# A change to a kernel

A Trainium2 kernel in raw Bass. Each change is traced through the code before it is run; then its result is given, and at the end why.

## The inputs

From the reference program:

~~~python
D_MODEL = 1024
BATCH = 1
SEQ = 1024
DEPTH = 1
DEC_BATCH = 8
DEC_SEQ = 4
PAST_LEN = 1024
PAGE_SIZE = 128
A_HEADS = 8
A_HEAD_DIM = 64
A_ROT_DIM = A_HEAD_DIM // 4
A_PATTERNS = ((128, 1), (512, 4), (2048, 16))
A_MAX_WINDOW = 2048
A_WIDTH = A_HEADS * A_HEAD_DIM
B_HEADS = 8
B_NOPE_DIM = 64
B_ROPE_DIM = 32
B_V_DIM = 64
B_Q_LORA = 384
B_KV_LORA = 256
D_FF = 4 * D_MODEL
PLE_DIM = 256
ROPE_THETA = 500000.0
RMS_EPS = 1e-6
Q_BLOCK = 128
IN_SPLITS = (A_WIDTH, A_WIDTH, A_WIDTH, B_Q_LORA, B_KV_LORA, B_ROPE_DIM, D_MODEL, D_MODEL)
D_IN = sum(IN_SPLITS)
kernel_name = 'hybrid_dilated_mla_decoder_step'
_drawn_inputs = setup_inputs
def setup_inputs(seed: int = 0) -> dict:
    key = jax.random.key(seed)
    ks = jax.random.split(key, 26)
    n_pages = PAST_LEN // PAGE_SIZE
    n_used = DEC_BATCH * n_pages
    n_phys = (5 * n_used + 3) // 4
    wb = min(A_MAX_WINDOW, PAST_LEN)
    f32 = jnp.float32
    def nrm(k, shape, scale=1.0):
        return jax.random.normal(k, shape, f32) * scale
    def gain(k, shape):
        return 1.0 + 0.05 * jax.random.normal(k, shape, f32)
    page_table = jax.random.permutation(ks[6], n_phys)[:n_used].reshape(DEC_BATCH, n_pages).astype(jnp.int32)
    return {
        'x_prompt': nrm(ks[0], (BATCH, SEQ, D_MODEL)),
        'x_sample': nrm(ks[1], (DEC_BATCH, DEC_SEQ, D_MODEL)),
        'cache_win_k': nrm(ks[2], (DEPTH, DEC_BATCH, wb, A_HEADS, A_HEAD_DIM)),
        'cache_win_v': nrm(ks[3], (DEPTH, DEC_BATCH, wb, A_HEADS, A_HEAD_DIM)),
        'cache_ckv': nrm(ks[4], (DEPTH, n_phys, PAGE_SIZE, B_KV_LORA)),
        'cache_kpe': nrm(ks[5], (DEPTH, n_phys, PAGE_SIZE, B_ROPE_DIM)),
        'page_table': page_table,
        'p_prompt': nrm(ks[7], (DEPTH, BATCH, SEQ, PLE_DIM)),
        'p_sample': nrm(ks[8], (DEPTH, DEC_BATCH, DEC_SEQ, PLE_DIM)),
        'g_mix': gain(ks[9], (DEPTH, D_MODEL)),
        'w_in': nrm(ks[10], (DEPTH, D_MODEL, D_IN), D_MODEL ** -0.5),
        'g_q': gain(ks[11], (DEPTH, B_Q_LORA)),
        'w_uq': nrm(ks[12], (DEPTH, B_Q_LORA, B_HEADS * (B_NOPE_DIM + B_ROPE_DIM)), B_Q_LORA ** -0.5),
        'g_kv': gain(ks[13], (DEPTH, B_KV_LORA)),
        'w_uk': nrm(ks[14], (DEPTH, B_KV_LORA, B_HEADS, B_NOPE_DIM), B_KV_LORA ** -0.5),
        'w_uv': nrm(ks[15], (DEPTH, B_KV_LORA, B_HEADS, B_V_DIM), B_KV_LORA ** -0.5),
        'w_oa': nrm(ks[16], (DEPTH, A_WIDTH, D_MODEL), A_WIDTH ** -0.5),
        'w_ob': nrm(ks[17], (DEPTH, B_HEADS * B_V_DIM, D_MODEL), (B_HEADS * B_V_DIM) ** -0.5),
        'w_o': nrm(ks[18], (DEPTH, D_MODEL, D_MODEL), D_MODEL ** -0.5),
        'g_ffn': gain(ks[19], (DEPTH, D_MODEL)),
        'w_up': nrm(ks[20], (DEPTH, D_MODEL, D_FF), D_MODEL ** -0.5),
        'w_down': nrm(ks[21], (DEPTH, D_FF, D_MODEL), D_FF ** -0.5),
        'g_ple': gain(ks[22], (DEPTH, D_MODEL)),
        'w_ple_gate': nrm(ks[23], (DEPTH, D_MODEL, D_MODEL), D_MODEL ** -0.5),
        'w_ple': nrm(ks[24], (DEPTH, PLE_DIM, D_MODEL), PLE_DIM ** -0.5),
        'g_final': gain(ks[25], (D_MODEL,)),
    }
def setup_inputs(seed=0):
    import zlib
    import numpy as np
    out = dict(_drawn_inputs(seed))
    spreads = {}
    factors = {'cache_kpe': 3.624, 'g_q': 8.0, 'g_ple': 22.136}
    for name, (base, spread) in spreads.items():
        noise = np.random.default_rng([zlib.crc32(name.encode()), seed]).standard_normal(out[name].shape)
        drawn = base * np.exp(spread * noise) if base else spread * noise
        out[name] = __import__('jax').numpy.asarray(drawn.astype(out[name].dtype))
    for name, factor in factors.items():
        out[name] = (out[name] * factor).astype(out[name].dtype)
    return out
~~~

## The kernel

This version passes the check below. Parts that the changes do not touch are left out, as marked.

~~~python
import itertools
from contextlib import ExitStack
import numpy as np
import concourse.bass as bass
from concourse import mybir
F32 = mybir.dt.float32
F32R = mybir.dt.float32r
I32 = mybir.dt.int32
ALU = mybir.AluOpType
ACT = mybir.ActivationFunctionType
P = 128
D = 1024
SEQ = 1024
NSEQ, TDEC = 8, 4
NS = NSEQ * TDEC
T = SEQ + NS
NT = SEQ // P + 1
ROWS = [P] * (NT - 1) + [NS]
NCH = 3
CH = T // NCH
# ... lines 21 to 25 left out
BH = E + RD
# ... lines 27 to 44 left out
R2 = R1 + 2 * KD * T * BYTES
RW = R2 + 2 * KD * T * BYTES
RX = RW + 6 * KD * P * BYTES
RM = RX + KD * T * BYTES
# ... lines 49 to 59 left out
class Program:
    def __init__(self, nc, io):
# ... lines 62 to 97 left out
        self.y_prompt = io["y_prompt"]
        self.y_sample = io["y_sample"]
# ... lines 100 to 107 left out
def build(nc, io):
    with ExitStack() as ctx:
# ... lines 110 to 115 left out
        g.bank = ctx.enter_context(nc.psum_tensor("bank", [P, 8, 512], F32))
        dram = lambda name, shape: nc.dram_tensor(name, shape, F32, kind="Internal").ap()
        g.xt_d = dram("xt_d", (P, KD, T))
        g.p_t_d = dram("p_t_d", (P, 2, T))
        g.gate_d = dram("gate_d", (2, KD, P, T))
        g.q_d = dram("q_d", (T, H * E))
        g.k_d = dram("k_d", (T, H * E))
        g.v_d = dram("v_d", (T, H * E))
# ... lines 124 to 128 left out
        g.rstd_bc = room("rstd_bc", [P, T])
# ... lines 130 to 132 left out
        g.sq = room("tail_square", [P, CH])
        g.root = room("lat_root", [P, 2, NT])
        g.w_loaded = [ctx.enter_context(nc.semaphore(f"w_loaded{j}")) for j in range(2)]
        g.w_hi, g.w_split, g.full, g.free = (
            ctx.enter_context(nc.semaphore(n)) for n in ("w_hi", "w_split", "full", "free"))
# ... lines 138 to 140 left out
        g.h_hi = room("h_hi", [P, KD, T], F32R)
        g.h_lo = room("h_lo", [P, KD, T], F32R)
# ... lines 143 to 147 left out
        g.qb_t = room("qb_t", [P, H, T])
# ... lines 149 to 153 left out
        g.ckv_t = room("ckv_t", [P, 2, T])
# ... lines 155 to 168 left out
        g.o_hi = room("o_hi", [P, KD, T], F32R)
        g.o_lo = room("o_lo", [P, KD, T], F32R)
# ... lines 171 to 191 left out
def project_natural(g):
# ... lines 193 to 226 left out
    (consts, x_squared, tr, t_copied, hg_ready, hi_done, lo_done, stat_ready, rstd_ready, diag_ready, bc_full,
     bc_got, gain_in, gain_t, set_up, got_gain, p_full, p_got, rstd8_set) = map(g.sem, (
         "consts", "x_squared", "tr", "t_copied", "hg_ready", "hi_done", "lo_done", "stat_ready", "rstd_ready",
         "diag_ready", "bc_full", "bc_got", "gain_in", "gain_t", "set_up", "got_gain", "p_full", "p_got", "rstd8_set"))
# ... lines 231 to 252 left out
    with nc.Block() as block:
        @block.sync
        def _(sp):
            def load_x(t):
# ... lines 257 to 260 left out
                sp.dma_start(x_nat[:ROWS[t], t % 3, :], src).then_inc(x_in[t % 3], 16)
            def load_p(t):
# ... lines 263 to 265 left out
                sp.dma_start(p_nat[:ROWS[t], t % 2, :], src).then_inc(p_in[t % 2], 16)
# ... lines 267 to 276 left out
            for n, gain in enumerate((g.g_mix, g.g_ffn, g.g_ple, g.g_final)):
# ... lines 278 to 285 left out
            for t in range(NT):
                sp.wait_ge(t_copied, 2 * t + 2)
                toks = slice(t * P, t * P + ROWS[t])
                sp.dma_start(g.xt_d[:, :, toks], x_t[:, t % 2, :, :ROWS[t]]).then_inc(x_out[t % 2], 16)
# ... lines 290 to 300 left out
            for t in range(NT):
                sp.wait_ge(p_got, t + 1)
                toks = slice(t * P, t * P + ROWS[t])
                sp.dma_start(g.p_t_d[:, :, toks], p_t[:, t % 2, :, :ROWS[t]]).then_inc(p_out[t % 2], 16)
# ... lines 305 to 313 left out
            for t in range(NT):
                r = ROWS[t]
                sp.wait_ge(normed, t + 1)
                sp.wait_ge(turned, t + 1)
                for out, new, part in ((g.ckv_prompt, g.ckv_sample, slice(0, KL)), (g.kpe_prompt, g.kpe_sample, slice(KL, KL + RD))):
                    dst = out[0, 0, t * P:(t + 1) * P, :] if t < NT - 1 else new[0].rearrange("n t c -> (n t) c")
                    sp.dma_start(dst, g.ckv[:r, t, part]).then_inc(lat_out, 16)
# ... lines 321 to 325 left out
        def _(pool):
            for n in range(2 * NT):
                t, half = divmod(n, 2)
                pool.wait_ge(hi_done, n + 1)
                where = (slice(None), slice(4 * half, 4 * half + 4), slice(t * P, t * P + ROWS[t]))
                pool.tensor_tensor(g.h_lo[where], hg[:, n % 2, :, :ROWS[t]], g.h_hi[where].bitcast(F32),
# ... lines 332 to 349 left out
        def _(pe):
            def turn_x(t):
                pe.wait_ge(x_in[t % 3], 16 * (t // 3 + 1))
                for half in range(2):
# ... lines 354 to 356 left out
                    for k in range(4):
                        at = (4 * half + k) * P
                        last = pe.transpose(g.bank[:, 4 + n % 2, k * P:k * P + ROWS[t]],
                                            x_nat[:ROWS[t], t % 3, at:at + P], g.ident[:ROWS[t], :ROWS[t]])
                    last.then_inc(tr, 1)
            def product(s):
# ... lines 363 to 370 left out
                toks = slice(t * P, t * P + ROWS[t])
                out = g.bank[:ROWS[t], s % 4, :n]
# ... lines 373 to 390 left out
            for t in range(NT):
                r = ROWS[t]
# ... lines 393 to 396 left out
                if t >= 6:
                    pe.wait_ge(bc_got, 1)
# ... lines 399 to 412 left out
        def _(act):
# ... lines 414 to 423 left out
            def take(s):
                b, t = steps[s]
                r, n = ROWS[t], BLK_COLS[b][1]
# ... lines 427 to 457 left out
            for t in range(NT):
# ... lines 459 to 461 left out
                act.activation(square[:ROWS[t], :], x_nat[:ROWS[t], t % 3, :], ACT.Square,
                               accum_out=stat[:ROWS[t], t:t + 1]).then_inc(x_squared, 1)
                for half in range(2):
                    n = 2 * t + half
                    act.wait_ge(hg_ready, n + 1)
                    act.activation(g.h_hi[:, 4 * half:4 * half + 4, t * P:t * P + ROWS[t]], hg[:, n % 2, :, :ROWS[t]],
# ... lines 468 to 473 left out
            for s in range(NT - 4, 5 * NT):
# ... lines 475 to 482 left out
                if 2 * NT <= s < 3 * NT:
                    t = s - 2 * NT
                    for which, (x, w) in enumerate(((g.cq, QL), (g.ckv, KL))):
                        if t or which:
                            act.wait_ge(squared, 2 * t + which)
                        act.activation(lat_square[:ROWS[t], :w], x[:ROWS[t], t, :w], ACT.Square,
                                       accum_out=lat_stat[:ROWS[t], which, t:t + 1]).then_inc(squared, 1)
        @block.vector
        def _(dve):
# ... lines 492 to 497 left out
            for t in range(NT):
                for half in range(2):
                    n = 2 * t + half
                    r = ROWS[t]
# ... lines 502 to 517 left out
            for t in range(NT):
                r = ROWS[t]
# ... lines 520 to 522 left out
                if t % 3 == 2:
                    dve.wait_ge(bc_full, t + 1)
                    at, w = (t - 2) * P, 2 * P + r
                    dve.tensor_copy(g.rstd_bc[:, at:at + w], g.bank[:, 6 + t // 3 % 2, :w]).then_inc(bc_got, 1)
# ... lines 527 to 534 left out
            for m, (b, t) in enumerate(stored):
                if b == 4:
                    break
                r = ROWS[t]
# ... lines 539 to 565 left out
def multiply_chunk(pe, g, bank, j, c, ks, act_hi, act_lo, signal=1):
    out = g.bank[:, bank, :CH]
    cols = slice(c * CH, (c + 1) * CH)
    for n, (kw, ka) in enumerate(ks):
# ... lines 570 to 584 left out
def in_pairs(eng, n, body, peel=True):
# ... lines 586 to 589 left out
def first(i):
    return isinstance(i, int) and i == 0
START = [3 + 11 * s // 2 for s in range(NSEQ)]
TURNS = SK + 2
def samples_at(n):
    return [(s, n - at) for s, at in enumerate(START) if 0 <= n - at <= 6]
def project_gates(g):
    nc = g.nc
    room = Room(nc, g.gate_split_at + KD * 512 * BYTES, g.room_kept)
    scaled = room("gt_scaled", [P, 2, CH])
    gate = room("gate_out", [P, 2, T])
# ... lines 601 to 629 left out
    dst = g.gate_d.rearrange("a k p t -> (a k) p t")
# ... lines 631 to 633 left out
    before = lambda n, odd: len(range(odd, n, 2))
# ... lines 635 to 659 left out
    with nc.Block() as block:
# ... lines 661 to 789 left out
        def _(dve):
# ... lines 791 to 828 left out
            for n in range(n_chunks):
# ... lines 830 to 833 left out
                dve.tensor_tensor(scaled[:, n % 2, :], g.bank[:, c, :CH], g.rstd_bc[:, c * CH:(c + 1) * CH], ALU.mult).then_inc(g.free, 1)
# ... lines 835 to 849 left out
        def _(act):
# ... lines 851 to 855 left out
            for n in range(n_chunks):
# ... lines 857 to 861 left out
                act.activation(gate[:, j, c * CH:(c + 1) * CH], scaled[:, n % 2, :], ACT.Sigmoid).then_inc(gate_ready, 1)
                if c == NCH - 1:
                    act.wait_ge(gate_ready, n + 1)
                    act.dma_start(dst[m], gate[:, j, :]).then_inc(gate_out[j], 16)
# ... lines 866 to 873 left out
def load_latent_weights(g, sp):
    for k in range(3):
        src = g.w_uq[0, k * P:(k + 1) * P, :].rearrange("p (a two e) -> p a two e", two=2, e=BH)
        dst = g.w_uq_sb[:, k, :].rearrange("p (a e) -> p a e", e=2 * BH)
        sp.dma_start(dst[:, :, :BH], src[:, :, 0, :]).then_inc(g.l_in, 16)
        sp.dma_start(dst[:, :, BH:BH + RD], src[:, :, 1, E:]).then_inc(g.l_in, 16)
        sp.dma_start(dst[:, :, BH + RD:], src[:, :, 1, :E]).then_inc(g.l_in, 16)
# ... lines 881 to 886 left out
QW = 2 * E + 3 * RD
# ... lines 888 to 893 left out
def project_latents(g):
# ... lines 895 to 915 left out
    with nc.Block() as block:
# ... lines 917 to 923 left out
        def _(pool):
            pool.memset(q_nat[:, :, :].rearrange("p b (a e) -> p b a e", e=QW)[:, :, :, BH:P], 0.0).then_inc(clear, 1)
            for t in range(NT):
                r = ROWS[t]
# ... lines 928 to 950 left out
        def _(pe):
            def turn_queries_latent(t):
                r = ROWS[t]
# ... lines 954 to 958 left out
            def turn_keys_latent(t):
                r = ROWS[t]
# ... lines 961 to 970 left out
            def queries(t):
                r = ROWS[t]
# ... lines 973 to 987 left out
            def turn_queries(t):
                r = ROWS[t]
# ... lines 990 to 1058 left out
        def _(act):
            def high_query_weights(k):
                act.activation(uq_hi[:, k, :], g.w_uq_sb[:, k, :], ACT.Copy).then_inc(uq_hi_s, 1)
            def high_latents(t):
                r = ROWS[t]
# ... lines 1064 to 1072 left out
            def turned_out(t):
                r = ROWS[t]
# ... lines 1075 to 1085 left out
            for t in range(NT):
                r = ROWS[t]
                if t + 1 < NT:
                    high_latents(t + 1)
                for half in range(2):
# ... lines 1091 to 1096 left out
                    dst = q_nat[:r, t % 2, :].rearrange("p (a e) -> p a e", e=QW)[:, 2 * half:2 * half + 2, :]
                    src = g.bank[:r, n % 4, :QL].rearrange("p (a e) -> p a e", a=2)
                    act.activation(dst[:, :, :BH], src[:, :, :BH], ACT.Copy, scale=root_q[:r, t:t + 1])
                    act.activation(dst[:, :, P:], src[:, :, BH:], ACT.Copy, scale=root_q[:r, t:t + 1]).then_inc(qg, 1)
# ... lines 1101 to 1113 left out
        def _(dve):
# ... lines 1115 to 1117 left out
            def scale_latents(t):
                r = ROWS[t]
# ... lines 1120 to 1124 left out
            def take_keys(t):
                r = ROWS[t]
# ... lines 1127 to 1136 left out
            def rotate_queries(t):
                r = ROWS[t]
# ... lines 1139 to 1184 left out
def attend_latent(g, ahead):
# ... lines 1186 to 1191 left out
    prob_t = Room(nc, R1, R1 + H // 2 * T * BYTES)("latent_prob_t", [P, 2, 2, NT - 1, P])
# ... lines 1193 to 1360 left out
def attend_window(g, window):
# ... lines 1362 to 1382 left out
    with nc.Block() as block:
# ... lines 1384 to 1404 left out
        def _(pe):
# ... lines 1406 to 1430 left out
            def transposes(s):
                pair, i = steps[s]
                for side in range(2):
# ... lines 1434 to 1436 left out
                    for n, (what, at) in enumerate(turned(i)):
                        last = pe.transpose(g.bank[:, 4 + side, n * P:(n + 1) * P], prob[:, side, s % 3, at:at + P], g.ident[:, :])
                    last.then_inc(t_full, 1)
            def values(s):
# ... lines 1441 to 1449 left out
                for n, (what, c) in enumerate(blocks):
# ... lines 1451 to 1481 left out
        def _(dve):
# ... lines 1483 to 1509 left out
            for s in range(N):
                if s == N // 2:
                    late = (slice(None), slice(0, H // 2), slice(SEQ, T))
# ... lines 1513 to 1545 left out
class CachedPages:
# ... lines 1547 to 1549 left out
    def __init__(self, g):
# ... lines 1551 to 1554 left out
        low = Room(nc, R1 + KD * T * BYTES, R1 + (KD + H // 2) * T * BYTES)
# ... lines 1556 to 1562 left out
        for b in range(2):
            at = g.ckv_t_at + b * T * BYTES
# ... lines 1565 to 1568 left out
        at = s * NPAGE + n
# ... lines 1570 to 1591 left out
def load_cached_window(sp, cache, s, dst, arrived):
    far = cache[0, s, 0:PAST // 2].rearrange("(m r) h e -> m r (h e)", r=16)
    for r in range(4):
        sp.dma_start(dst[32 * r:32 * r + 32, 0, :], far[:, r, :]).then_inc(arrived, 16)
    sp.dma_start(dst[:, 1:, :], cache[0, s, PAST // 2:].rearrange("(a p) h e -> p a (h e)", p=P)).then_inc(arrived, 16)
def attend_latent_sample(g, ahead, window):
# ... lines 1598 to 1600 left out
    room = Room(nc, R1, R1 + H // 2 * T * BYTES)
# ... lines 1602 to 1653 left out
    with nc.Block() as block:
# ... lines 1655 to 1824 left out
        def _(dve):
# ... lines 1826 to 1859 left out
            take_keys(dve.tensor_copy, dve, 7, 1)
            take_result(0)
            largest(1)
            for m in (1, 3):
                take_window(dve.tensor_copy, dve, m)
            invert(1)
            take_probs(dve.tensor_copy, dve, 1, 1)
            take_new(1)
            take_window(dve.tensor_copy, dve, 5)
            take_values(1)
            take_window(dve.tensor_copy, dve, 7)
            take_result(1)
            take_window(dve.tensor_copy, dve, 9)
            dve.wait_ge(uv_full, 1)
            for odd in range(2):
                lo = E * odd
                src = g.bank[lo:lo + E, odd, :P].rearrange("p (a c) -> p a c", a=4)
                place = (slice(lo, lo + E), slice(H // 2, H), slice(SEQ, T))
                dve.tensor_copy(g.o_hi[place], src).then_inc(o_hi_s, 1)
                dve.wait_ge(o_hi_s, odd + 1)
                dve.tensor_tensor(g.o_lo[place], src, g.o_hi[place].bitcast(F32), ALU.subtract)
            for m in (11, 13, 15):
                take_window(dve.tensor_copy, dve, m)
HALF = T // 2
CW = HALF // 2
NP = FF // (2 * P)
Q = 4 * P
PRODUCTS = ("p1", "p2", "p6", "p5", "p7", "p3", "p4")
DOWN = ("d0", "d1", "d2", "d3")
TOKENS = {"p1": 0, "p7": 1, "p6": 2, "p3": 3, "p5": 4, "p2": 5, "p4": 6}
LAST = NP - 1
LATE = (0, 1, 3, 2)
LATE_HIGHS = (0, 1, 3, (5, 0), 2, (6, 0), (6, 1), (5, 1))
# ... lines 1893 to 1899 stand in the diff
TAKES = {True: ("c22+x", "c21+p3", "c22+p5", "c22f", "c21+p5", "c21f", "c12+x", "c12f", "c11+p2", "c11f"),
         False: ("c11+p2", "c11f", "c22+x", "c22f", "c21+z", "c21f", "c12f")}
SUMS = {True: ("t3", "t1", "t2", "t4"), False: ("t1", "t2", "t3", "t4")}
def program_of_products():
    order = [(0, name) for name in ("p1", "p7", "p6", "p3", "p5", "p4", "p2")]
    for i in range(1, LAST):
        order += [(i, name) for name in PRODUCTS[:2] + DOWN + PRODUCTS[2:]]
    order += [(LAST, name) for name in PRODUCTS[:2] + ("d0",) + PRODUCTS[2:]]
    return order + [(LAST, "d1"), (NP, "d0"), (LAST, "d2"), (NP, "d1"), (LAST, "d3"), (NP, "d2"), (NP, "d3")]
ORDER = program_of_products()
ENTRY = {key: n for n, key in enumerate(ORDER)}
ENDS = list(itertools.accumulate(6 if name in DOWN else 1 for _, name in ORDER))
DONE = dict(zip(ORDER, ENDS))
ENDS_OF_CHUNKS = 6 * sum(name in DOWN for _, name in ORDER)
CHUNK = dict(zip(ORDER, itertools.accumulate([0] + [6 if name in DOWN else 0 for _, name in ORDER[:-1]])))
def bank_of(i, name):
    if i == 0:
        return {"p1": 0, "p6": 0, "p4": 0, "p7": 2, "p3": 2, "p5": 4, "p2": 6}[name]
    x = 2 * (i % 2)
    return {"p1": x, "p6": x, "p7": x, "p4": x, "p2": 2 - x, "p5": 4, "p3": 4}[name]
def loads_of(n):
    if n >= 4:
        quad = "w21" if n == 4 else "w22"
        return [(i, quad) for i in range(NP)] + [(NP, "d2" if n == 4 else "d3")]
    j = n % 2
    own, downs = ("w11", "w12")[j], ("d0", "d2") if j == 0 else ("d1", "d3")
    keys = []
    for i in range(NP + 1):
        if i == NP:
            keys += [(NP, ("d0", "d1")[j])] if n >= 2 else []
        elif i % 2 == n // 2:
            keys.append((i, own))
# ... lines 1932 to 1934 left out
QUAD = {key: (n, at) for n in range(6) for at, key in enumerate(loads_of(n))}
# ... lines 1936 to 1953 left out
def run_tail(g):
# ... lines 1955 to 1957 left out
    g.hg, g.tmp = room("f_hg", [P, 2, CH]), room("f_tmp", [P, 2, CH])
    g.gate_in_sb = room("f_gates", [P, 2, 2, CH])
    g.stat, g.root = room("f_stat", [P, NT]), room("y_root", [P, NT])
    room = Room(nc, R2, RW)
    z = (room("z_hi", [P, KD, T], F32R), room("z_lo", [P, KD, T], F32R))
# ... lines 1963 to 1970 left out
    g.a = [(high("a_hi", [P, 2, T], F32R), high("a_lo", [P, 2, T], F32R))]
    room = Room(nc, R2)
    g.a.append((room("a2_hi", [P, 2, T], F32R), room("a2_lo", [P, 2, T], F32R)))
    room = Room(nc, RM)
    g.c = {name: room(name, [P, HALF]) for name in C_NAMES}
    g.squares_of = Room(nc, RM + KD * P * BYTES)("h3_squares", [P, T])
# ... lines 1977 to 1984 left out
    h3 = g.h3 = (room("h3_hi", [P, KD, T], F32R), room("h3_lo", [P, KD, T], F32R))
    room = Room(nc, R2 + NT * P * BYTES)
    g.total = room("final_total", [P, T])
    g.sig = room("ple_sig", [P, 2, CH])
    g.ple_tmp = room("ple_tmp", [P, 2, CH])
    room = Room(nc, R2 + 4 * T * BYTES, R2 + 12 * T * BYTES)
# ... lines 1991 to 1993 left out
    g.p_hi = room("p_hi", [P, 2, T], F32R)
    g.p_t = Room(nc, room.next)("p_t_sb", [P, 2, T])
    g.p_lo = room("p_lo", [P, 2, T], F32R)
    ple_stage = g.ple_stage = Room(nc, RM)("w_stage_ple", [P, 2, KD, P])
    g.ple_hg = Room(nc, RM + 4 * HALF * BYTES)("ple_hg", [P, 2, CH])
    ple_split = g.ple_w = Room(nc, RW, RX)("wu_ple", [P, 2, 3, KD, P], F32R)
    g.x = Room(nc, RX, RM)("x_res", [P, KD, T])
    near, far = Room(nc, R2 + 12 * T * BYTES, RW)("y_near", [P, 4, D]), Room(nc, R1, R2)("y_far", [P, NT - 4, D])
    g.y = [near[:, t, :] if t < 4 else far[:, t - 4, :] for t in range(NT)]
    (g.hg_s, g.hi_s, g.lo_s, g.sq_s, g.acc_s, g.clear_s, g.x_in, g.sum_s, g.stat_s, g.mean_s, g.root_s,
     g.diag_s, g.bc_s, g.bc_got, g.p_in, g.wp_in, g.p_hi_s, g.p_lo_s, g.wp_lo_s, g.sig_s, g.px_s, g.pdone_s, g.y_full) = map(g.sem, (
# ... lines 2005 to 2015 left out
    y_out = [g.sem(f"y_out{j}") for j in range(3)]
    g.parts = 0
    g.squares = 3 * NCH * KD
    g.steps = []
    merge = Step(g, "merge", None, (g.o_hi, g.o_lo), z, per_unit=6)
    out = g.out_step = Step(g, "residual", g.w_o[0], z)
    ple = Step(g, "ple", g.w_ple_gate[0], h3, per_unit=6)
    with nc.Block() as block:
        @block.sync
        def _(sp):
            for st in (merge, out):
                def pair(i, st=st):
                    for j in range(2):
                        sp.wait_ge(g.w_split, i * 2 + st.unit + j - 1)
                        if st.kind == "merge":
                            load_merge_unit(sp, g, i * 2 + j, j)
                            load_residual(sp, g, i * 2 + j - 2)
                        else:
                            sp.dma_start(g.w_stage[:, j], columns(st.w, i * 2 + j)).then_inc(g.w_loaded[j], 16)
                with sp.Fori(1 if st.kind == "merge" else 0, KD // 2) as i:
                    pair(i)
                if st.kind == "merge":
                    for k in range(KD - 2, KD):
                        load_residual(sp, g, k)
            load_mlp(sp, g)
            sp.wait_ge(g.m_done, DONE[LAST, "p4"])
            sp.dma_start(g.wp[:, :, :], g.w_ple[0].rearrange("(k p) c -> p k c", p=P)).then_inc(g.wp_in, 16)
            sp.dma_start(g.p_t[:, :, :], g.p_t_d).then_inc(g.p_in, 16)
            sp.wait_ge(g.a_lo_s, 4 * NP)
            sp.dma_start(ple_stage[:, 0], columns(ple.w, 0)).then_inc(g.w_loaded[0], 16)
            sp.wait_ge(g.acc_s, 2 * NCH * KD)
            sp.dma_start(ple_stage[:, 1], columns(ple.w, 1)).then_inc(g.w_loaded[1], 16)
            with sp.Fori(1, KD // 2) as i:
                for j in range(2):
# ... lines 2050 to 2058 stand in the diff
        @block.gpsimd
        def _(pool):
            def merge_pair(i, st=merge):
                for j in range(2):
                    if not first(i):
                        pool.wait_ge(g.w_loaded[j], (i * 2 + st.turn + 2) * 16)
                        pool.wait_ge(g.full, i * (2 * st.per_unit) + st.chunk - (st.per_unit if j == 0 else 0))
                        split_weights(pool, g, j, i * 2 + st.unit + j + 1)
                    if j == 1:
                        low_parts(pool, g, st, i, 0)
                    elif not first(i):
                        low_parts(pool, g, st, i - 1, 1)
            in_pairs(pool, KD, merge_pair)
            for i in range(KD // 2):
                for j in range(2):
                    low_of_weights(pool, g, j, 2 * i + j)
                    if j == 1:
                        low_of_unit(pool, g, 2 * i)
                    elif i:
                        low_of_unit(pool, g, 2 * i - 1)
                    else:
                        low_parts(pool, g, merge, KD // 2 - 1, 1)
            split_mlp(pool, g)
            split_last(pool, g, ple_stage, ple_split, ple.unit)
            pool.wait_ge(g.stat_s, 4)
            inverse_root(pool, g, g.stat[:, :], g.stat[:, :], 1.0 / D, g.mean_s, 2, g.root_s)
            low_of_gate(pool, g, 1)
            with pool.Fori(1, KD // 2) as i:
                for j in range(2):
                    pool.wait_ge(g.w_loaded[j], (i + ple.turn + 1) * 16)
                    pool.wait_ge(g.full, i * (2 * ple.per_unit) + ple.chunk - (ple.per_unit if j == 0 else 0))
                    split_ple(pool, g, ple_stage, ple_split, j, i * 2 + ple.unit + j + 1)
            for n, tiles in enumerate((slice(0, EARLY), slice(EARLY, NT))):
# ... lines 2092 to 2094 left out
        def _(pe):
            for st in (merge, out):
                def pair(i, st=st):
                    for j in range(2):
                        pe.wait_ge(g.w_split, i * 2 + st.unit + j + 1)
                        for n in range(st.per_unit):
                            c, half = (n // 2, n % 2) if st.kind == "merge" else (n, 0)
                            if first(i) and j == 0 and st.prev and half == 0:
                                pe.wait_ge(g.lo_s, st.part - 2 + c)
                            pe.wait_ge(g.free, i * (2 * st.per_unit) + st.chunk + st.per_unit * j + n - 5)
                            ks = [(4 * half + k, 4 * half + k) for k in range(4)] if st.kind == "merge" else [(k, k) for k in range(KD)]
                            signal = 1
                            if st.kind == "merge" and first(i) and j == 0 and n < 4:
                                if half == 1:
                                    continue
                                signal = 2
                            multiply_chunk(pe, g, (st.per_unit * j + n) % 6, j, c, ks, *st.act, signal=signal)
                in_pairs(pe, KD, pair)
            multiply_mlp(pe, g)
            for m in range(KD - 2):
                embed_unit(pe, g, ple, m)
            embed_last_pair(pe, g, ple)
            write_products(pe, g)
        @block.vector
        def _(dve):
            dve.memset(g.rstd_bc[:, :], 0.0).then_inc(g.clear_s, 1)
            dve.memset(g.stat[:, :], float(D)).then_inc(g.stat_s, 1)
            in_pairs(dve, KD, lambda i: take_merge(dve, g, merge, i))
            dve.wait_ge(g.x_in, 16 * KD)
            dve.wait_ge(g.clear_s, 1)
            for m in range(KD):
                take_output_unit(dve, g, m)
            accumulate_mlp(dve, g)
            dve.wait_ge(g.m_done, ENDS[-1])
# ... lines 2129 to 2136 stand in the diff
            with dve.Fori(1, KD // 2 - 1) as i:
                take_embedding(dve, g, ple, i)
            take_embedding(dve, g, ple, KD // 2 - 1, BY_CHUNK)
            take_y(g, dve, Y_DVE[0])
            dve.wait_ge(g.sum_s, 4)
            dve.tensor_copy(g.stat[:, EARLY:NT - 1], g.bank[:, 7, EARLY:NT - 1])
            dve.tensor_copy(g.stat[:NS, NT - 1:], g.bank[:NS, 7, NT - 1:NT]).then_inc(g.stat_s, 1)
            for t in Y_DVE[1:]:
                take_y(g, dve, t)
        @block.scalar
        def _(act):
            for q in range(2):
                load_gates(act, g, 0, q)
            def merge_pair(i, last=False):
                for q in range(6):
                    act.wait_ge(g.hg_s, i * 6 + merge.part + q + 1)
                    act.activation(chunk_of(z[0], i, q), g.hg[:, q % 2:q % 2 + 1, :], ACT.Copy).then_inc(g.hi_s, 1)
                    if last and q == 2:
                        high_of_weights(act, g, 0)
                    if not (last and q >= 4):
                        load_gates(act, g, i + (q + 2) // 6, (q + 2) % 6, i * 6 + q + 1)
            merge_pair(0)
            with act.Fori(1, KD // 2 - 1) as i:
                merge_pair(i)
            merge_pair(KD // 2 - 1, last=True)
            high_of_weights(act, g, 1)
            for m in range(KD):
                high_of_unit(act, g, m)
            round_mlp(act, g)
            def ple_pair(i, order=IN_TURN):
                def sigmoid(q):
                    act.wait_ge(g.free, i * 12 + ple.chunk + 2 * q + 1)
                    act.activation(g.sig[:, q % 2, :], g.ple_tmp[:, q % 2, :], ACT.Sigmoid).then_inc(g.sig_s, 1)
                def square(q):
                    act.wait_ge(g.px_s, i * 6 + q + 1)
                    act.wait_ge(g.acc_s, i * 6 + 2 * NCH * KD + q)
                    act.activation(g.sq[:, :].unsqueeze(1), chunk_at(g.x, i, order[q]), ACT.Square).then_inc(g.sq_s, 1)
                if first(i):
                    for q in range(3):
                        sigmoid(q)
                    for q in range(3):
                        square(q)
                for q in range(3 if first(i) else 0, 6):
                    sigmoid(q)
                    if order is BY_CHUNK and q == 5:
                        take_y(g, act, 0)
                    square(q)
            ple_pair(0)
            with act.Fori(1, KD // 2 - 1) as i:
                ple_pair(i)
# ... lines 2187 to 2192 stand in the diff
        n = NCH * m + c
        x = g.x[:, m:m + 1, c * CH:(c + 1) * CH]
        bank = (NCH * (m % 2) + c) % 6
        dve.wait_ge(g.full, st.chunk + n + 1)
        dve.tensor_tensor(x, g.bank[:, bank:bank + 1, :CH], x, ALU.add).then_inc(g.free, 1)
        if m < KD - 1 or c < NCH - 1:
            add_square(dve, g, g.rstd_bc, c, n + 1)
        if m == KD - 1 and c == 1:
            sum_weights(dve, g, 0, "t3")
            sum_weights(dve, g, 0, "t1")
    dve.wait_ge(g.free, st.chunk + NCH * (m + 1))
    k = m % 4
    near, far = g.x[:, k, :HALF], g.x[:, k, HALF:]
    if m < 4:
        dve.tensor_tensor(g.k_sum[1][:, k, :], near, far, ALU.subtract).then_inc(g.k_sum_s, 1)
        return
    if m == KD - 1:
        sum_weights(dve, g, 0, "t2")
        sum_weights(dve, g, 0, "t4")
    both = g.c[C_NAMES[k]]
    dve.tensor_tensor(both[:, :], far, g.x[:, m, HALF:], ALU.add).then_inc(g.k_sum_s, 1)
    dve.wait_ge(g.k_sum_s, 3 * m - 7)
    dve.tensor_tensor(g.k_sum[2][:, k, :], both[:, :], near, ALU.subtract).then_inc(g.k_sum_s, 1)
    if m == KD - 1:
        low_of_both(dve, g, 0)
    dve.wait_ge(g.k_sum_s, 3 * m - 6)
    dve.tensor_tensor(g.k_sum[3][:, k, :], g.x[:, m, :HALF], g.k_sum[2][:, k, :], ALU.subtract).then_inc(g.k_sum_s, 1)
def low_of_both(dve, g, k):
    dve.wait_ge(g.late_hi_s, LATE_HIGHS.index(k) + 1)
    dve.tensor_tensor(g.k_lo[4][:, k, :], g.c[C_NAMES[k]][:, :], g.k_hi[4][:, k, :].bitcast(F32), ALU.subtract).then_inc(g.late_lo_dve, 1)
def high_of_both(act, g, k):
    if k == 0:
        act.wait_ge(g.full, g.out_step.chunk + NCH * KD)
    act.wait_ge(g.k_sum_s, 3 * k + 5)
    act.activation(g.k_hi[4][:, k, :], g.c[C_NAMES[k]][:, :], ACT.Copy).then_inc(g.late_hi_s, 1)
def late_part(g, n, half):
    ks, cols = slice(2 * half, 2 * half + 2), {5: slice(0, HALF), 6: slice(HALF, T)}[n]
# ... lines 2230 to 2246 left out
def square_of_chunk(act, g, m, c):
# ... lines 2248 to 2251 left out
    act.activation(g.sq[:, :].unsqueeze(1), g.x[:, m:m + 1, c * CH:(c + 1) * CH], ACT.Square).then_inc(g.sq_s, 1)
# ... lines 2253 to 2363 left out
    n, at = QUAD[i, name]
# ... lines 2365 to 2377 left out
        at = 4 * (int(name[2]) - 1) + k
# ... lines 2379 to 2470 left out
def split_last(pool, g, stage, split, at):
    low_entry(pool, g, LAST, "d1")
    pool.wait_ge(g.taken, takes_until(LAST, "c12f"))
    pool.memset(g.rstd_bc[:, :], 0.0).then_inc(g.clear_s, 1)
# ... lines 2475 to 2495 left out
    s, n, bank = slot_of(i, name), TOKENS[name], bank_of(i, name)
# ... lines 2497 to 2507 left out
def multiply_down(pe, g, i, name):
# ... lines 2509 to 2514 left out
    for q in range(6):
# ... lines 2516 to 2522 left out
        out, cols = g.bank[:, 4 + n % 4, :CH], slice(c * CH, (c + 1) * CH)
# ... lines 2524 to 2528 left out
def multiply_mlp(pe, g):
    st = g.out_step
    for i, name in ORDER:
# ... lines 2532 to 2534 left out
        if i == 0:
# ... lines 2536 to 2544 left out
            elif name == "p3":
                pe.wait_ge(g.free, st.chunk + NCH * KD)
                pe.wait_ge(g.acc_s, NCH * KD)
                sum_features(pe, g, g.rstd_bc, 5)
# ... lines 2549 to 2557 left out
            elif name == "p2":
                pe.wait_ge(g.bc_got, 2)
                pe.wait_ge(g.late_lo_pool, 2)
        elif name == "p1":
            if i == 1:
                pe.wait_ge(g.bc_got, 3)
# ... lines 2564 to 2582 left out
def take(dve, g, i, label):
    at, name = takes_until(i, label), label[:3]
    c = g.c[name][:, :]
    t = int(name[2]) - 1
    rstd = g.rstd_bc[:, t * HALF:(t + 1) * HALF]
    if label[3] == "f":
# ... lines 2589 to 2594 left out
        if i == 0:
            dve.wait_ge(g.bc_got, 3)
# ... lines 2597 to 2609 left out
def add_down(dve, g, i, name, qs=range(6)):
    for q in qs:
        n = CHUNK[i, name] + q
        m, c = 2 * int(name[1]) + q // 3, q % 3
        x = g.x[:, m, c * CH:(c + 1) * CH]
        dve.wait_ge(g.m_done, DONE[i, name] - 5 + q)
        dve.tensor_tensor(x, g.bank[:, 4 + n % 4, :CH], x, ALU.add).then_inc(g.x_added, 1)
def accumulate_mlp(dve, g):
    low_of_last(dve, g, 2)
    add_square(dve, g, g.rstd_bc, NCH - 1, NCH * KD)
# ... lines 2620 to 2630 left out
    take_factors(dve, g, 0, 3, CW)
# ... lines 2632 to 2687 left out
def add_last_squares(dve, g, m):
# ... lines 2689 to 2691 left out
    dve.tensor_tensor(g.rstd_bc[:, :], g.rstd_bc[:, :], g.squares_of[:, :], ALU.add).then_inc(g.acc_s, NCH)
# ... lines 2693 to 2772 left out
        high_quad(act, g, i, "c12")
    act.wait_ge(g.wp_in, 16)
    act.activation(g.wp_hi[:, :, :], g.wp[:, :, :], ACT.Copy).then_inc(g.p_hi_s, 1)
    act.wait_ge(g.p_in, 16)
    act.activation(g.p_hi[:, :, :], g.p_t[:, :, :], ACT.Copy).then_inc(g.p_hi_s, 1)
    high_entry(act, g, NP, "d1")
    for m in range(KD):
        if m == 2:
            high_entry(act, g, LAST, "d3")
            high_entry(act, g, NP, "d2")
        if m == 4:
            high_entry(act, g, NP, "d3")
            act.wait_ge(g.e_ready, ENTRY[LAST, "d3"] + 1)
            high_of_gate(act, g, 0)
        act.wait_ge(g.x_added, CHUNK[NP, f"d{m // 2}"] + m % 2 * 3 + 3)
        act.activation(g.h3[0][:, m, :], g.x[:, m, :], ACT.Copy).then_inc(g.h3_hi_s, 1)
        if m:
            act.wait_ge(g.acc_s, NCH * (KD + m))
        act.activation(g.squares_of[:, :], g.x[:, m, :], ACT.Square).then_inc(g.sq_s, NCH)
    act.wait_ge(g.m_done, ENDS[-1])
    high_of_gate(act, g, 1)
def high_of_gate(act, g, m):
    act.wait_ge(g.w_loaded[m], (g.steps[-1].turn + 1) * 16)
    for k in range(KD):
        part = g.ple_stage[:, m, k, :]
        done = act.activation(part, part, ACT.Copy, scale=g.gains[:, 2, k:k + 1])
    done.then_inc(g.ple_gained, 1)
    act.wait_ge(g.ple_gained, m + 1)
    act.activation(g.ple_w[:, m, 0], g.ple_stage[:, m], ACT.Copy).then_inc(g.w_hi, 1)
def low_of_gate(pool, g, m):
    pool.wait_ge(g.w_hi, g.steps[-1].unit + m + 1 - KD)
    pool.tensor_tensor(g.ple_w[:, m, 1], g.ple_stage[:, m], g.ple_w[:, m, 0].bitcast(F32), ALU.subtract).then_inc(g.w_split, 1)
# ... lines 2805 to 2810 stand in the diff
    eng.wait_ge(g.y_full, t + 1)
    out, src = g.y[t][:r, :], g.bank[:r, 2 * (t % 3):2 * (t % 3) + 2, :].rearrange("p a b -> p (a b)")
    if t in Y_DVE:
        eng.tensor_scalar(out, src, g.root[:r, t:t + 1], None, ALU.mult).then_inc(g.y_got[1], 1)
    else:
        eng.activation(out, src, ACT.Copy, scale=g.root[:r, t:t + 1]).then_inc(g.y_got[0], 1)
def load_merge_unit(sp, g, m, j):
    for half, w in enumerate((g.w_oa, g.w_ob)):
        sp.dma_start(g.w_stage[:, j, 4 * half:4 * half + 4, :], columns(w[0], m)).then_inc(g.w_loaded[j], 16)
def load_residual(sp, g, k):
    part = (slice(None), bass.ds(k, 1), slice(None))
    sp.dma_start(g.x[part], g.xt_d[part]).then_inc(g.x_in, 16)
def chunk_of(x, i, q):
    c = q % 3
    return x[:, bass.ds(i * 2 + q // 3, 1), c * CH:(c + 1) * CH]
def chunk_at(x, i, place):
    return x[:, bass.ds(i * 2 + place[0], 1), place[1] * CH:(place[1] + 1) * CH]
def split_weights(pool, g, j, n):
    one = g.ones[:, 0:1].unsqueeze(2).to_broadcast([P, KD, P])
    pool.tensor_tensor(g.wu_hi[:, j], g.w_stage[:, j], one, ALU.mult).then_inc(g.w_hi, 1)
    pool.wait_ge(g.w_hi, n)
    pool.tensor_tensor(g.wu_lo[:, j], g.w_stage[:, j], g.wu_hi[:, j].bitcast(F32), ALU.subtract).then_inc(g.w_split, 1)
def low_parts(pool, g, st, i, j):
    if not st.out:
        return
    for c in range(NCH):
        q = 3 * j + c
        pool.wait_ge(g.hi_s, i * 6 + st.part + q + 1)
        pool.tensor_tensor(chunk_of(st.out[1], i, q), g.hg[:, q % 2:q % 2 + 1, :], chunk_of(st.out[0], i, q).bitcast(F32),
                           ALU.subtract).then_inc(g.lo_s, 1)
def load_gates(act, g, i, q, free=None):
    if free is not None:
        act.wait_ge(g.hg_s, free)
    c = q % 3
    src = g.gate_d.rearrange("a k p t -> k p a t")[bass.ds(i * 2 + q // 3, 1), :, :, c * CH:(c + 1) * CH]
    act.dma_start(g.gate_in_sb[:, q % 2], src.rearrange("k p a t -> p (k a) t")).then_inc(g.gates_in[q % 2], 16)
def take_merge(dve, g, st, i):
    for q in range(6):
        dve.wait_ge(g.gates_in[q % 2], (i * 3 + q // 2 + 1) * 16)
        for half in range(2):
            n = 2 * q + half
            dve.wait_ge(g.full, i * 12 + st.chunk + n + 1)
            if half == 0 and not (first(i) and q == 0):
                dve.wait_ge(g.hg_s, i * 6 + q)
            dve.tensor_tensor(g.tmp[:, half, :], g.bank[:, n % 6, :CH], g.gate_in_sb[:, q % 2, half, :], ALU.mult).then_inc(g.free, 1)
        dve.wait_ge(g.free, i * 12 + st.chunk + 2 * q + 2)
        if not (first(i) and q < 2):
            dve.wait_ge(g.lo_s, i * 6 + st.part + q - 1)
        dve.tensor_tensor(g.hg[:, q % 2, :], g.tmp[:, 0, :], g.tmp[:, 1, :], ALU.add).then_inc(g.hg_s, 1)
def take_embedding(dve, g, st, i, order=IN_TURN):
    def embed(q):
        c, bank = order[q][1], 2 * (q % 3)
        x = chunk_at(g.x, i, order[q])
        gate, embedding = (3 + q, q) if first(i) and q < 3 else (2 * q, 2 * q + 1)
# ... lines 2865 to 2871 stand in the diff
        dve.wait_ge(g.free, i * 12 + st.chunk + 2 * q + 2)
        dve.tensor_tensor(x, x, g.ple_hg[:, q % 2:q % 2 + 1, :], ALU.add).then_inc(g.px_s, 1)
    def account(q):
        x = chunk_at(g.x, i, order[q])
        add_square(dve, g, g.total, order[q][1], i * 6 + st.square + q + 1)
        dve.tensor_scalar(x, x, g.gains[:, 3, bass.ds(i * 2 + order[q][0], 1)], None, ALU.mult).then_inc(g.pdone_s, 1)
    if first(i):
        for q in range(3):
            embed(q)
        for q in range(3):
            account(q)
    for q in range(3 if first(i) else 0, 6):
        if order is BY_CHUNK and q == 5:
            dve.wait_ge(g.stat_s, 5)
            dve.wait_ge(g.sum_s, 3)
            dve.tensor_copy(g.stat[:, :EARLY], g.bank[:, 7, :EARLY]).then_inc(g.stat_s, 1)
        embed(q)
        account(q)
def add_square(dve, g, total, c, at):
    dve.wait_ge(g.sq_s, at)
    cols = slice(c * CH, (c + 1) * CH)
    dve.tensor_tensor(total[:, cols], total[:, cols], g.sq[:, :], ALU.add).then_inc(g.acc_s, 1)
def embed_unit(pe, g, st, m):
    def gate(c, ks=range(KD)):
        if m == 0:
            pe.wait_ge(g.h3_lo_s, min(ks[-1], KD - 2) + 1)
            if ks[-1] == KD - 1:
                pe.wait_ge(g.h3_lo_last, 1)
        if ks[0] == 0:
            pe.wait_ge(g.free, st.chunk + 6 * m + 2 * c - 5)
        out, cols = g.bank[:, 2 * c, :CH], slice(c * CH, (c + 1) * CH)
        for k in ks:
            w, v = g.ple_w[:, m % 2, 0, k], g.ple_w[:, m % 2, 1, k]
# ... lines 2905 to 2910 left out
    def embedding(c):
# ... lines 2912 to 2915 left out
        out = g.bank[:, 2 * c + 1, :CH]
        for k in range(2):
            w, v = g.wp_hi[:, k, m * P:(m + 1) * P], g.wp_lo[:, k, m * P:(m + 1) * P]
            a, b = g.p_hi[:, k, c * CH:(c + 1) * CH], g.p_lo[:, k, c * CH:(c + 1) * CH]
# ... lines 2920 to 2923 left out
    if m == 0:
# ... lines 2925 to 2933 left out
        sum_features(pe, g, g.rstd_bc, 7)
# ... lines 2935 to 2937 left out
        spread_products(pe, g, 1, 2, CH)
# ... lines 2939 to 2943 left out
def embed_last_pair(pe, g, st):
    first_chunk = st.chunk + 6 * (KD - 2)
    def gate(p, ks=range(KD)):
# ... lines 2947 to 2950 left out
        out, cols = g.bank[:, 2 * (p % 3), :CH], slice(c * CH, (c + 1) * CH)
# ... lines 2952 to 2959 left out
    def embedding(p):
        j, c = BY_CHUNK[p]
        m, cols = KD - 2 + j, slice(c * CH, (c + 1) * CH)
        pe.wait_ge(g.free, first_chunk + 2 * p - 4)
        out = g.bank[:, 2 * (p % 3) + 1, :CH]
# ... lines 2965 to 2969 left out
            last = pe.matmul(out, v, a, start=False, stop=k == 1)
        last.then_inc(g.full, 1)
    for p in range(5):
        gate(p)
        embedding(p)
    gate(5, range(4))
    pe.wait_ge(g.acc_s, g.squares - 2)
    sum_features(pe, g, g.total, 7, range(EARLY))
    pe.wait_ge(g.pdone_s, NCH * KD - 2)
    pe.wait_ge(g.free, g.chunks - 4)
    turn_tile(pe, g, 0)
    gate(5, range(4, KD))
    embedding(5)
def spread_products(pe, g, n, bank, at, taken=None):
    pe.wait_ge(g.diag_s, n + 1)
    for b in range(2):
        for t in range(4):
            last = pe.matmul(g.bank[:, 6 + b, t * P:(t + 1) * P], g.ones[:, :], g.diag[n][:, 4 * b + t, :], start=True, stop=True)
        last.then_inc(g.bc_s, 1)
    if taken is not None:
        pe.wait_ge(g.taken, taken)
    pe.matmul(g.bank[:, bank, at:at + NS], g.ones[:NS, :], g.diag[n][:NS, NT - 1, :NS], start=True, stop=True).then_inc(g.bc_s, 1)
def sum_features(pe, g, total, bank=7, tiles=range(NT)):
    for t in tiles:
        last = pe.matmul(g.bank[:ROWS[t], bank, t:t + 1], total[:, t * P:t * P + ROWS[t]], g.ones[:, 0:1], start=True, stop=True)
    last.then_inc(g.sum_s, 1)
def copy_feature_sums(dve, g):
    dve.wait_ge(g.sum_s, 1)
    dve.wait_ge(g.stat_s, 1)
    dve.tensor_copy(g.stat[:, :NT - 1], g.bank[:, 5, :NT - 1])
    dve.tensor_copy(g.stat[:NS, NT - 1:], g.bank[:NS, 5, NT - 1:NT]).then_inc(g.stat_s, 1)
def make_factors(dve, g, n):
    dve.wait_ge(g.root_s, n + 1)
# ... lines 3003 to 3012 stand in the diff
    dve.tensor_copy(g.stat[:, :NT - 1], g.bank[:, 7, :NT - 1])
    dve.tensor_copy(g.stat[:NS, NT - 1:], g.bank[:NS, 7, NT - 1:NT]).then_inc(g.stat_s, 1)
def turn_tile(pe, g, t):
    r = ROWS[t]
    for k in range(KD):
        last = pe.transpose(g.bank[:r, 2 * (t % 3) + k // 4, (k % 4) * P:(k % 4 + 1) * P], g.x[:, k, t * P:t * P + r], g.ident[:, :])
    last.then_inc(g.y_full, 1)
def write_products(pe, g):
    pe.wait_ge(g.free, g.chunks - 2)
    turn_tile(pe, g, 1)
    pe.wait_ge(g.free, g.chunks)
    turn_tile(pe, g, 2)
    wait_y(pe, g, 0)
    turn_tile(pe, g, 3)
    pe.wait_ge(g.acc_s, g.squares)
    sum_features(pe, g, g.total, 7, range(EARLY, NT))
    pe.wait_ge(g.pdone_s, NCH * KD)
    for t in range(4, NT):
        wait_y(pe, g, t - 3)
        turn_tile(pe, g, t)
_INS = ["x_prompt", "x_sample", "cache_win_k", "cache_win_v", "cache_ckv", "cache_kpe", "page_table", "p_prompt",
        "p_sample", "g_mix", "w_in", "g_q", "w_uq", "g_kv", "w_uk", "w_uv", "w_oa", "w_ob", "w_o", "g_ffn", "w_up",
        "w_down", "g_ple", "w_ple_gate", "w_ple", "g_final"]
_OUTS = {
    "y_prompt": (1, SEQ, D), "y_sample": (NSEQ, TDEC, D),
    "win_k_prompt": (1, 1, SEQ, H, E), "win_v_prompt": (1, 1, SEQ, H, E),
    "ckv_prompt": (1, 1, SEQ, KL), "kpe_prompt": (1, 1, SEQ, RD),
    "win_k_sample": (1, NSEQ, PAST + TDEC, H, E), "win_v_sample": (1, NSEQ, PAST + TDEC, H, E),
    "ckv_sample": (1, NSEQ, TDEC, KL), "kpe_sample": (1, NSEQ, TDEC, RD),
}
def _log_count(dist):
    count = sum(((dist >= 0) & (dist <= w) & (dist % d == 0)).astype(np.float32) for w, d in PATTERNS)
    return np.where(count > 0, np.log(np.maximum(count, 1)), NEG).astype(np.float32)
# ... lines 3046 to 3078 left out
~~~

## The check

Each version is built for the chip and then run in the instruction-level simulator with its race detector on. The run must end, and the outputs must be finite and agree with the reference within bounds. A version can fail by a data race, a semaphore race, a deadlock, NaN or inf, wrong values, a read of memory that it has not written, or a refusal by the build. The simulator fills memory that was never written with NaN and refuses most reads of bytes that still belong to an earlier tile. The race detector takes semaphore waits and drains, with what follows from them, as order. Queue order serves between TensorE's matmuls and transposes, except in the row-tile case below; on another engine it does not order a compute instruction's write after an earlier compute instruction's read, whatever the distance. It also counts as data races, when nothing orders them, two engines on one PSUM bank and 32-partition quadrant, reads included; two matmuls from different row tiles of one tiling mode into one bank and quadrant; and two Pool instructions in which different Q7 cores both read or both write the same 16 partitions, the cores being counted from each operand's start partition. A wait on an engine's compute instruction covers its earlier compute instructions. Most reads of SBUF or PSUM bytes last written under another tensor's name are refused, padding included.

## Change 1, to the kernel above

~~~diff
--- before.py
+++ after.py
@@ -1893,7 +1893,8 @@
 IN_TURN = tuple((q // 3, q % 3) for q in range(6))
 BY_CHUNK = ((0, 0), (0, 1), (1, 0), (1, 1), (0, 2), (1, 2))
 EARLY = 5
-Y_ACT, Y_DVE = (0, 2, 3, 5, 7), (1, 4, 6, 8)
+Y_ACT, Y_DVE = (0, 1, 3, 5, 7), (2, 4, 6, 8)
+SENT_BY_ACT = (5, 7)
 C_NAMES = ("c11", "c12", "c21", "c22")
 QUADS = {True: ("c22", "c21", "c12", "c11"), False: ("c11", "c22", "c21", "c12")}
 COPIES = {True: ("c11", "c12", "c22", "c21"), False: ("c11", "c21", "c22")}
@@ -2050,9 +2051,8 @@
                     sp.wait_ge(g.w_split, i * 2 + ple.unit + j - 1)
                     sp.dma_start(ple_stage[:, j], columns(ple.w, i * 2 + j)).then_inc(g.w_loaded[j], 16)
             for t in range(NT):
-                wait_y(sp, g, t)
-                dst = g.y_prompt[0, t * P:(t + 1) * P, :] if t < NT - 1 else g.y_sample.rearrange("s t d -> (s t) d")
-                sp.dma_start(dst, g.y[t][:ROWS[t], :]).then_inc(y_out[t % 3], 16)
+                if t not in SENT_BY_ACT:
+                    send_y(sp, g, t, y_out)
             for j in range(3):
                 sp.wait_ge(y_out[j], 16 * len(range(j, NT, 3)))
             sp.wait_ge(g.copied, 16 * 2 * NSEQ)
@@ -2129,8 +2129,7 @@
             dve.memset(g.total[:, :], 0.0).then_inc(g.clear_s, 1)
             copy_sums(dve, g, 2)
             make_factors(dve, g, 1)
-            take_factors(dve, g, 1, 2, CH)
-            dve.wait_ge(g.bc_got, 6)
+            take_factor(dve, g, 1, 0, 2, CH)
             dve.wait_ge(g.clear_s, 3)
             dve.memset(g.stat[:, :], float(D)).then_inc(g.stat_s, 1)
             take_embedding(dve, g, ple, 0)
@@ -2187,6 +2186,8 @@
             ple_pair(KD // 2 - 1, BY_CHUNK)
             for t in Y_ACT[1:]:
                 take_y(g, act, t)
+                if t in SENT_BY_ACT:
+                    send_y(act, g, t, y_out)
 def take_output_unit(dve, g, m):
     st = g.out_step
     for c in range(NCH):
@@ -2805,6 +2806,10 @@
 def wait_y(eng, g, t):
     taken = Y_DVE if t in Y_DVE else Y_ACT
     eng.wait_ge(g.y_got[t in Y_DVE], taken.index(t) + 1)
+def send_y(eng, g, t, out):
+    wait_y(eng, g, t)
+    dst = g.y_prompt[0, t * P:(t + 1) * P, :] if t < NT - 1 else g.y_sample.rearrange("s t d -> (s t) d")
+    eng.dma_start(dst, g.y[t][:ROWS[t], :]).then_inc(out[t % 3], 16)
 def take_y(g, eng, t):
     r = ROWS[t]
     eng.wait_ge(g.root_s, 3 if t < EARLY else 4)
@@ -2865,7 +2870,11 @@
         dve.wait_ge(g.full, i * 12 + st.chunk + gate + 1)
         if q >= 2 or not first(i):
             dve.wait_ge(g.sig_s, i * 6 + q - 1)
+        if first(i) and q < 3:
+            dve.wait_ge(g.bc_got, 4 + q)
         dve.tensor_tensor(g.ple_tmp[:, q % 2, :], g.bank[:, bank, :CH], g.rstd_bc[:, c * CH:(c + 1) * CH], ALU.mult).then_inc(g.free, 1)
+        if first(i) and q < 2:
+            take_factor(dve, g, 1, q + 1, 2, CH)
         dve.wait_ge(g.full, i * 12 + st.chunk + embedding + 1)
         dve.wait_ge(g.sig_s, i * 6 + q + 1)
         dve.tensor_tensor(g.ple_hg[:, q % 2, :], g.bank[:, bank + 1, :CH], g.sig[:, q % 2, :], ALU.mult).then_inc(g.free, 1)
@@ -3003,10 +3012,13 @@
     shape = [P, NT, P]
     dve.tensor_tensor(g.diag[n][:, :, :], g.ident[:, :].unsqueeze(1).to_broadcast(shape),
                       g.stat[:, :].unsqueeze(2).to_broadcast(shape), ALU.mult).then_inc(g.diag_s, 1)
+def take_factor(dve, g, n, b, third, at):
+    bank, first_col, a, z = ((6, 0, 0, 512), (7, 0, 512, 1024), (third, at, 1024, T))[b]
+    dve.wait_ge(g.bc_s, 3 * n + b + 1)
+    dve.tensor_copy(g.rstd_bc[:, a:z], g.bank[:, bank, first_col:first_col + z - a]).then_inc(g.bc_got, 1)
 def take_factors(dve, g, n, third, at):
-    for b, (bank, first_col, a, z) in enumerate(((6, 0, 0, 512), (7, 0, 512, 1024), (third, at, 1024, T))):
-        dve.wait_ge(g.bc_s, 3 * n + b + 1)
-        dve.tensor_copy(g.rstd_bc[:, a:z], g.bank[:, bank, first_col:first_col + z - a]).then_inc(g.bc_got, 1)
+    for b in range(3):
+        take_factor(dve, g, n, b, third, at)
 def copy_sums(dve, g, n):
     dve.wait_ge(g.stat_s, 2 * n - 1)
     dve.wait_ge(g.sum_s, n)
~~~

### Trace

1. The hunks, in order:
   - `Y_ACT, Y_DVE`: tile 1 moves to Scalar and tile 2 to Vector. `SENT_BY_ACT = (5, 7)` is new.
   - SP output loop: skips tiles 5 and 7, and the rest go through `send_y`, with `y_out[t % 3]`.
   - Vector before `take_embedding(..., 0)`: `take_factors(dve, g, 1, 2, CH)` and the wait for `bc_got` 6 become one `take_factor` for b=0 (bank 6).
   - Scalar tail: `send_y(act, ...)` after tiles 5 and 7.
   - `send_y`: the old three lines, made a helper.
   - `embed`: for the first pair, a wait `bc_got >= 4 + q` for q = 0..2, and `take_factor` q+1 after the gate product of q = 0 and 1 (bank 7, then bank 2 from column CH).
   - `take_factor`: the old loop body. `take_factors` calls it three times.

2. Tile swap. Scalar's `y_got[0]` order is 0, 1, 3, 5, 7; Vector's `y_got[1]` order is 2, 4, 6, 8. `wait_y` uses the index in the tuple, so tile 1 means `y_got[0] >= 2` and tile 2 means `y_got[1] >= 1`. PE tile t reuses the banks of tile t-3: tile 4 waits for tile 1 (banks 2, 3), tile 5 for tile 2 (banks 4, 5), tile 8 for tile 5 (`y_got[0] >= 4`). All agree.

3. Could the swap deadlock? Vector now takes tile 2 before copying the second sums. Tile 2 needs `y_full >= 3`, and PE reaches it after `free >= g.chunks`, which Vector's last `embed` gives before `take_y`. `root_s` 3 comes from the early sums, copied by Vector at q == 5. PE then waits for tile 0, turns tile 3 and sums into bank 7; none of this needs tile 2 taken. Scalar's tile 5 needs `root_s` 4, which follows Vector's copy. No cycle. Tiles 0 to 3 lie in `y_near`, and the two movers are gated by `y_full` 2 and 3, so the writes keep an order behind PE.

4. Sends from Scalar. `wait_y(act, g, 5)` waits `y_got[0] >= 4` and tile 7 waits `>= 5`, so each DMA follows completion of its own producer. Tile 5 increments `y_out[2]`, tile 7 `y_out[1]`. Can two issuers sharing a semaphore meet a wait in different ways? The only wait shown is `16 * len(range(j, NT, 3))` = 48, the sum of all three DMAs for each j, so every increment is needed. The Trainium skill warns about intermediate values with DMAs in flight together; 48 is the full count. Both are plain SBUF-to-DRAM copies, legal from Scalar. This closes.

5. Which factor does each product need? CH = 1056/3 = 352. Bank 6 gives columns 0–511, bank 7 gives 512–1023, bank 2 columns 352–383 give 1024–1055.
   - q=0 reads 0–351 after `bc_got` 4.
   - q=1 reads 352–703 after `bc_got` 5.
   - q=2 reads 704–1055 after `bc_got` 6.

   The counts fit: `take_factors` for n=0 gave 3, and `bc_s` waits are 4, 5, 6. The writes at 512 and at 1024 do not overlap the columns read by the preceding product. Values are right.

6. The removed wait `bc_got` 6 stood before `dve.memset(g.stat[:, :], float(D))`. Does that memset still follow the read of `g.stat` in `make_factors`? The remaining `take_factor` waits `bc_s >= 4`, which PE gives only after `pe.wait_ge(g.diag_s, n + 1)` = 2, the completion of that read. Ordered.

7. Do the later PSUM reads keep their banks? Bank 7, now read after the q=0 product: the next PE write printed is the `g.total` sum in `embed_last_pair`, behind `acc_s` counts that Vector reaches much later. Bank 6 is read as before.

8. Bank 2 is different: it is the gate bank of chunk 1, `out = g.bank[:, 2 * c, :CH]` with c = 1. On Vector the order is now:
   - q=0 gate product, `free` = st.chunk + 1; then factor 1.
   - q=0 embedding product, `free` = st.chunk + 2.
   - q=1 gate product from bank 2, `free` = st.chunk + 3.
   - `take_factor(dve, g, 1, 2, 2, CH)`: reads bank 2, columns 352–383.
   - q=1 embedding product, `free` = st.chunk + 4.

   When may PE write bank 2 again? For m = 1, `pe.wait_ge(g.free, st.chunk + 6 * m + 2 * c - 5)` gives st.chunk + 6 + 2 - 5 = st.chunk + 3. That is met by the q=1 gate product alone, the instruction before the factor copy.

9. Is anything else ordering the copy before that matmul? `bc_got` 6 comes from the copy, but Vector alone waits for it in the printed lines (`4 + q` with q=2), and that gates `free` = st.chunk + 5, which serves chunk 2, not chunk 1. The weight waits of unit 1 lead to Pool's `low_of_gate` and Scalar's `high_of_gate`; Pool's preceding `stat_s` 4 dates from `copy_sums`, also earlier. The embedding of chunk 0 in unit 1 would need chunk 0's products, again before the copy. A wait on an instruction covers earlier ones, not this later one. Before the change all three copies were complete (`bc_got` 6) before the first `free` of this step, so the count of 3 sufficed.

10. Columns 352–383 do not overlap columns 0–351. The Trainium skill's PSUM page says collisions are by bank and quadrant, disjoint columns included, and both accesses cover all four quadrants. Vector reading and TensorE writing bank 2 with no order is therefore a bank conflict, even though the copy is short and PE has chunk 0's matmuls to do first.

11. Parts of `embed_unit` are left out, among them the lines after `spread_products`. A hidden PE wait for `bc_got` 6 would matter: ahead of unit 0's gate 1 it would deadlock, since copy 2 now follows that gate's product; ahead of unit 1 it would close the race. The printed lines show neither, and the old order made the second unnecessary.

12. Weighing: the tile swap, the Scalar sends, the factor columns and the `stat` memset all close. The bank 2 copy placed after the `free` increment that releases bank 2 does not close. The forecast is a data race, a PSUM bank conflict between Vector's third factor copy and PE's chunk 1 gate of unit 1. A hidden wait making it a deadlock or a pass is less likely.

Verdict before the run: it fails with a data race (chance of passing: 17 in 100).

### Result

The version failed with a data race.

~~~text
PsumBankConflict: PSUM bank conflict (core 0): DVE READ(bank) and the earlier PE WRITE(bank) both use PSUM bank 2, partitions 0-31, and nothing orders them: the earlier instruction is PE instruction #11488 and engine DVE is only synchronized with PE instructions through #11487.
Prior Instruction I-20223 :  PE Matmult out=[dt.float32@bank_set+1376:[[4096, 128], [1, 32]]] in=[dt.float32@f_diag1_12514_set+1024:[[1152, 32], [1, 32]], dt.float32@ones_50_set:[[128, 32], [1, 128]]] start_tensor_calc=True stop_tensor_calc=True tile_size=(32, 128) tile_position=(0, 0)  update:S[t_bc]++1
Current Instruction I-22854 : DVE TensorTensor wait:S[t_bc_got]>=5 out=[dt.float32@ple_tmp_12543_set+352:[[704, 128], [1, 352]]] in=[dt.float32@bank_set+1024:[[4096, 128], [1, 352]], dt.float32@rstd_bc_53_set+352:[[1056, 128], [1, 352]]] op=AluOpType.mult  update:S[free]++1
~~~

## Trying a fix

The message names the conflict on the other side of bank 2 from steps 8 to 10. I-20223 is the last matmul of `spread_products(pe, g, 1, 2, CH)`: it writes bank 2 from column 352 (1376 = 1024 + 352). I-22854 is the q=1 gate product, reading bank 2 columns 0–351. Vector has waited for `bc_s` 5 only, which reaches PE #11487; the last matmul is #11488. Its `full` wait evidently reaches no further, and `bc_got` 5 is Vector's own count. The change put `take_factor` b=2, with its `bc_s` 6 wait, after this product. This repair puts that wait before the product's read, and the copy before the `free` increment that releases bank 2 at st.chunk + 3. Taking factors 1 and 2 after the q=0 product supplies both.

~~~diff
--- before.py
+++ after.py
@@ -2874,6 +2874,7 @@
             dve.wait_ge(g.bc_got, 4 + q)
         dve.tensor_tensor(g.ple_tmp[:, q % 2, :], g.bank[:, bank, :CH], g.rstd_bc[:, c * CH:(c + 1) * CH], ALU.mult).then_inc(g.free, 1)
-        if first(i) and q < 2:
-            take_factor(dve, g, 1, q + 1, 2, CH)
+        if first(i) and q == 0:
+            for b in (1, 2):
+                take_factor(dve, g, 1, b, 2, CH)
         dve.wait_ge(g.full, i * 12 + st.chunk + embedding + 1)
         dve.wait_ge(g.sig_s, i * 6 + q + 1)
~~~

Vector passes `bc_s` 6 before reading bank 2 for q=1, and its factor copy precedes the `free` increment that PE awaits for unit 1's gate 1, so both sides close. The `bc_got` counts stay 4, 5, 6, and columns 512–1055 miss the q=0 product's 0–351. A deadlock is unlikely: the old order needed all three factors before any product. The left-out PE lines and the untested swap and sends remain the risk. Chance of passing: 88 in 100.

The patched version passed the check.

The run passes, so no race is left on either side of bank 2 in the simulator; the patched version was not run on a chip. The patch cures the fault and needs no wait beyond those of the three copies. It gives up one overlap: q=0's embedding product now also stands behind the third factor. Two factors still come after the first product. That overlap need not be given up: a third copy placed after q=0's embedding product and before q=1's gate product would also meet both conditions of the repair. That placement was not run. No run tested the tile swap or the Scalar sends alone.

## Why change 1 failed

The deciding rule is per bank and quadrant, disjoint columns included. It stands in the check and in the Trainium skill's PSUM page. Before the change, `take_factors` and the wait for `bc_got` 6 preceded every product, so the last factor matmul was complete before any product read bank 2.

By that page, overlapping accesses raise `PSUM_COLLISION`, and colliding reads mostly return wrong data, so a chip is exposed if the two accesses meet. Whether timing would bring the overlap about was not run; the bank 7 copy in between makes it unlikely for this pair.

The trace in hindsight. The forecast named the right kind of failure and the right bank, but a later pair. Step 12 is false in "a PSUM bank conflict between Vector's third factor copy and PE's chunk 1 gate of unit 1": as a forecast of the report it names the wrong pair, since the reported one is earlier. Step 5 is right about the values, but it checked only columns of `rstd_bc` and did not ask whether the third factor's matmul was done before the q=1 read of bank 2. The race of steps 8 and 9 recounts correctly and likely exists, but the message does not show it; the patched version closes it by issuing the third copy ahead of the q=1 product, whose `free` increment then covers it. Step 11 rested on left-out lines. The message excludes its deadlock branch: Vector had waited for `full` of unit 0's gate 1 and was still synchronised only through #11487, so that gate precedes the matmul that gives `bc_s` 6 and cannot wait for `bc_got` 6. Its other branch, a wait ahead of unit 1, stays open, but would not have ordered the reported pair.

To carry over. When a combined wait is split into per-part waits, check for every read that remains early whether the producer of a later part still writes the same PSUM bank and quadrant, at other columns too, as well as who may rewrite the bank afterwards.
